# A change to a kernel

A Trainium2 kernel in raw Bass. Each change is traced through the code before it is run; then its result is given, and at the end why.

## The inputs

From the reference program:

~~~python
D_MODEL = 1024
BATCH = 1
SEQ = 512
DEPTH = 2
GRID_W = 64
CTX_LEN = 256
BRANCH_W = D_MODEL // 2
N_BRANCH = 3
M_HEADS = 4
M_DV = BRANCH_W // M_HEADS
M_DQK = M_DV // 2
M_CHUNK = 128
M_INIT = -1e30
POOL_GROUPS = 4
POOL_GC = BRANCH_W // POOL_GROUPS
POOL_WINDOWS = (2, 4, 8, 16)
NA_HEADS = 8
NA_DH = BRANCH_W // NA_HEADS
NA_KH = 8
NA_KW = 16
N_EXPERTS = 16
EXPERT_FF = D_MODEL
EC_FACTOR = 2
ROPE_BASE = 10000.0
RMS_EPS = 1e-6
N_MOD = 6
SPLIT_SIZES = (M_HEADS * M_DQK, M_HEADS * M_DQK, M_HEADS * M_DV, M_HEADS * M_DV, 4 * M_HEADS,
               POOL_GROUPS * POOL_GC, NA_HEADS * NA_DH, NA_HEADS * NA_DH, NA_HEADS * NA_DH,
               N_BRANCH * D_MODEL)
PROJ_W = sum(SPLIT_SIZES)
kernel_name = 'hybrid_mlstm_pool_natten_ecmoe_dit'
_drawn_inputs = setup_inputs
def setup_inputs(seed: int = 0) -> dict:
    key = jax.random.key(seed)
    ks = jax.random.split(key, 20)
    f32 = jnp.float32
    def nrm(k, shape, scale):
        return jax.random.normal(k, shape, f32) * scale
    D = D_MODEL
    lin = jnp.linspace(3.0, 6.0, M_HEADS, dtype=f32)
    gb_base = jnp.zeros((4, M_HEADS), f32).at[1].set(lin).at[3].set(lin)
    return {
        'x': nrm(ks[0], (BATCH, SEQ, D), 1.0),
        'c': nrm(ks[1], (BATCH, D), 1.0),
        'ctx': nrm(ks[2], (BATCH, CTX_LEN, D), 1.0),
        'c_ctx': nrm(ks[3], (D,), 1.0),
        'norm_gain': 1.0 + nrm(ks[4], (DEPTH, 4, D), 0.05),
        'ada_w': nrm(ks[5], (DEPTH, D, N_MOD * D), 0.5 * D ** -0.5),
        'ada_b': nrm(ks[6], (DEPTH, N_MOD * D), 0.02),
        'w_in': nrm(ks[7], (DEPTH, D, PROJ_W), D ** -0.5),
        'mlstm_gate_bias': gb_base[None] + nrm(ks[8], (DEPTH, 4, M_HEADS), 0.1),
        'pool_w': nrm(ks[9], (DEPTH, POOL_GROUPS, POOL_GC, POOL_GC), POOL_GC ** -0.5),
        'pool_scale': 1.0 + nrm(ks[10], (DEPTH, BRANCH_W), 0.1),
        'na_rpb': nrm(ks[11], (DEPTH, NA_HEADS, 2 * NA_KH - 1, 2 * NA_KW - 1), 0.1),
        'w_branch': nrm(ks[12], (DEPTH, N_BRANCH, BRANCH_W, D), BRANCH_W ** -0.5),
        'w_out': nrm(ks[13], (DEPTH, D, D), D ** -0.5),
        'router_w': nrm(ks[14], (DEPTH, D, N_EXPERTS), D ** -0.5),
        'w_gate': nrm(ks[15], (DEPTH, N_EXPERTS, D, EXPERT_FF), D ** -0.5),
        'w_up': nrm(ks[16], (DEPTH, N_EXPERTS, D, EXPERT_FF), D ** -0.5),
        'w_down': nrm(ks[17], (DEPTH, N_EXPERTS, EXPERT_FF, D), EXPERT_FF ** -0.5),
    }
def setup_inputs(seed=0):
    import zlib
    import numpy as np
    out = dict(_drawn_inputs(seed))
    spreads = {}
    factors = {'na_rpb': 3.789}
    for name, (base, spread) in spreads.items():
        noise = np.random.default_rng([zlib.crc32(name.encode()), seed]).standard_normal(out[name].shape)
        drawn = base * np.exp(spread * noise) if base else spread * noise
        out[name] = __import__('jax').numpy.asarray(drawn.astype(out[name].dtype))
    for name, factor in factors.items():
        out[name] = (out[name] * factor).astype(out[name].dtype)
    return out
~~~

## The kernel

This version passes the check below. Parts that the changes do not touch are left out, as marked.

~~~python
import concourse.bass as bass
from concourse import mybir
from contextlib import ExitStack
F32 = mybir.dt.float32
F32R = mybir.dt.float32r
U32 = mybir.dt.uint32
ALU = mybir.AluOpType
ACT = mybir.ActivationFunctionType
AX = mybir.AxisListType
D, S, CTX, DEPTH = 1024, 512, 256, 2
TOK = S + CTX
P = 128
# ... lines 13 to 30 left out
CI, CU, CL, CMF, CMB, CNM, CED, CCOS, CSIN, CSEL = 0, 128, 256, 384, 512, 640, 768, 832, 1088, 1344
# ... lines 32 to 64 left out
def build(nc, A, out):
    ctx = ExitStack()
    with ctx:
# ... lines 68 to 70 left out
        def sem(name):
            if name not in made:
                made[name] = ctx.enter_context(nc.semaphore(name))
            return made[name]
# ... lines 75 to 84 left out
        zone = sb("zone", ZW)
# ... lines 86 to 100 left out
        def cut(area, off, pattern=None, width=None, parts=P, **k):
            ap = area[0:parts, off:off + width]
            return ap.rearrange(pattern, **k) if pattern else ap
# ... lines 104 to 119 left out
        ident = cst[:, CI:CI + P]
# ... lines 121 to 209 left out
        yjunk = cut(zone, 8192, None, 1024)
        xst = [cut(zone, at_, None, 1024) for at_ in (11264, 14336)]
        xT = [cut(zone, at_, "p (k t) -> p k t", 1024, k=KD) for at_ in (7168, 21504)]
        lg4 = [cut(zone, 22528 + P * i, None, P) for i in range(2)]
        xn = cut(zone, 12288, "p (t d) -> p t d", 6144, t=NT)
        junk = cut(zone, 24600, None, 1024)
        affT = cut(zone, 24740, None, S, parts=128)
        tv = cut(zone, 25500, None, 16, parts=128)
        ti = cut(zone, 25600, None, 16, parts=128).bitcast(U32)
        top_v = cut(zone, 25520, None, 64, parts=2 * NE)
        tif = cut(zone, 25680, None, 96, parts=2 * NE)
        idx_f = cut(zone, 25780, None, NE)
        gidx = cut(zone, 25800, None, NE + 2).bitcast(U32)
        icur = cut(zone, 25820, None, 1).bitcast(U32)
        twide = cut(zone, 26100, "p (x g n) -> p x g n", 512, parts=2 * NE, x=2, g=2)
        gval = cut(zone, 25822, "p (g e) -> p g e", 2 * NE, g=2)
        sidx = cut(zone, 25854, "p (g e) -> p g e", 2 * NE, g=2).bitcast(U32)
        gcur = cut(zone, 25886, None, 2)
        iprev = cut(zone, 25888, None, 2).bitcast(U32)
        aexp = cut(zone, 25900, "p (t e) -> p t e", NT * NE, t=NT)
        asum, arec = cut(zone, 26000, None, NT), cut(zone, 26010, None, NT)
        xe = cut(zone, 18432, None, 1024)
        gained_last = [cut(zone, 4096 * i, None, 1024) for i in range(2)]
        gained = [cut(zone, 19456 + 1024 * i, None, 1024) for i in range(2)]
        xeT = cut(zone, 19456, "p (k c) -> p k c", 768, k=KD)
# ... lines 235 to 241 stand in the diff
        idxf, idx1 = cut(zone, 26620, None, NE), cut(zone, 26640, None, 1)
        HOT_BANKS = ((4, 5), (7, 6))
        LAST_PS = (2, 3, 0, 1)
        HELD = ((3, ((zone, 29744, 3), (x_raw, 4096, 1))), (5, ((x_raw, 5120, 1), (zone, 16384, 2), (zone, 27928, 1))))
        PS = [ctx.enter_context(nc.psum_tensor(f"ps{i}", [P, 1024], F32)) for i in range(4)]
        def bank(j):
            return PS[j // 2][:, (j % 2) * 512:(j % 2) * 512 + 512]
        v_dram = [dram(f"v_dram{l}", (S, BW)) for l in range(DEPTH)]
        xn_dram = [dram(f"xn_dram{l}", (TOK, D)) for l in range(DEPTH)]
        x_dram = [dram(f"x_dram{l}", (S, D)) for l in range(DEPTH)]
        moe_dram = [dram("moe_lat", (S, D)), dram("moe_ctx", (CTX, D))]
        mod_dram = dram("mod_dram", (2, D, 2))
        g_dram = [dram(f"g_dram{l}", (D, 2)) for l in range(DEPTH)]
        u_dram = [dram(f"u_dram{l}", (64, P)) for l in range(DEPTH)]
        units, filled = {}, [0] * 6
        def add(key, src, slot, pat, **k):
            filled[slot] += 1
            units[key] = (src, slot, filled[slot], pat, k)
        w_in, ada, wbr, wout = A["w_in"], A["ada_w"], A["w_branch"], A["w_out"]
        def kn512(w, c):
            return w[:, c:c + 512].rearrange("(k p) n -> p k n", p=P)
        def ada_rows2(l, j):
            g, u = j // 4, j % 4
            return ada[l][256 * u:256 * u + 256, 2048 * g:2048 * g + 2048].rearrange("(k p) n -> p k n", p=P)
        ORDER = ((("ada", 0), 0), (("ada", 1), 1), (("ada", 2), 2), (("ada", 3), 3), (("qk", 0), 1), (("qk", 1), 2), (("v", 0), 0),
# ... lines 267 to 292 left out
        SPLITS = [(name, half) for name in ("qk", "v", "o", "kn", "qn", "vn", "pu") for half in HALVES.get(name, (0, 1))] \
            + [(name, q) for q in range(12) for name in ("bg", "wb")]
        NSP = len(SPLITS)
        PER = dict(half=7, h_hi=8, x_back=80, hss=1, hroot=1, m_nd=12, m_qcs=12, logit=6, wa_hi=7, wa_lo=7, x_new=6, x_T=6, xT_a=6, xT_d=6, xst=6, rstx=6, route=6, lg4=6, n3_ss=6, x_tile=6, xn_out=48, pu=4, pw_in=16, rope=4,
                   qk_tr=6, qkT=6, m_s=12, m_qc=12, m_sd=12, m_num=12,
                   m_um=12, m_D=12, m_kv=10, m_vw=10, m_C=10, m_hs=6, mg_mm=24, mg_sg=24, mg_free=24,
                   mg_added=15, unit_done=96, br_hi=16, br_lo=12, gsil=16, hid=17, hid_T=16, hidL=16, icur=17, iprev=16, ig_free=17, xe_T=17, xeT=17, y_T=16,
                   yfm=32, ytm=17, xe_in=288, y_added=512, proj=12, proj_out=12, np=14, np_out=14, oproj=6,
                   osig=6, hfin=6, mT=6, mtr=6, tab_in=256, a_bm=16, a_s=48, a_exp=48, a_max=48, a_tr=48, a_rec=24,
                   a_pT0=24, a_pT1=24, a_pv=24, a_B=12, a_fin=12, pup=4, pin=4, pmap=4, y=6, yss=12)
        def w_ready(s):
            return sem(f"w_ready{s}")
        released = {}
        def n1_dve(l, what, n):
            return 18 * l + {"rstd": n + n // 2 + 1, "xn": n + n // 2 + 2, "scale": 10, "low": 11 + n}[what]
        WA_ORDER = (0, 1, None, 2, 3, 4, 5)
        def wa(l, t):
            return PER["wa_lo"] * l + WA_ORDER.index(t) + 1
        def nt(l):
            return NT if l == 0 else LT
        def TW(l):
            return P * nt(l)
        def streams(l):
            return [(0, 0, S)] + ([(1, S, CTX)] if l == 0 else [])
        def br_hi(b):
            return br_up[:, b] if b < 2 else br_lo[:, 0]
# ... lines 319 to 325 stand in the diff
        GATE_PE = ("gsel", "gsum", "gT", "gbc", "uT")
        GATE_DVE = ("fabs", "lf", "ga", "cm", "gexp", "uS")
        END_PE = ("h_used", "crow_mm", "afftr", "grow0", "grow1", "toptr")
        END_DVE = ("scale2", "acc7", "asub", "aff", "affT", "top", "icur0")
        END_ACT = ("aexp", "growS1")
        def end_pe(l, name):
            return len(END_PE) * l + END_PE.index(name) + 1
        def end_dve(l, name):
            return len(END_DVE) * l + END_DVE.index(name) + 1
        def end_act(l, name):
            return len(END_ACT) * l + END_ACT.index(name) + 1
        def gate_pe(l, name):
            return len(GATE_PE) * l + GATE_PE.index(name) + 1
        def gate_dve(l, name):
            return len(GATE_DVE) * l + GATE_DVE.index(name) + 1
        QK_BANKS, V_BANKS = (0, 1, 2, 3, 4, 5), (6, 0, 1, 2, 3, 4)
        def first_visit(r, c):
            return (FW.index(c) < BWD.index(c)) == (r == 0)
        def scan_outputs(l):
            return [(r, (FW, BWD)[r][st]) for st in range(6) for r in range(2) if (FW, BWD)[r][st] < nt(l)]
        def att_steps(l):
            st = [("L", hg, b, 2 * hg + i) for hg in range(2) for b in range(NB) for i in range(2)]
            if l == 0:
                st += [("C", hg, b, 2 * hg + i) for hg in range(2) for b in range(CT) for i in range(2)]
            return st
# ... lines 351 to 354 left out
        def _(pe):
            mm, tr = nc.tensor.matmul, nc.tensor.transpose
# ... lines 357 to 366 left out
            def rows3(dst, k, kk, t, w, start, stop, n0=0):
                for n, (a, b) in enumerate(((hi_r, w[0]), (hi_r, w[1]), (lo_r, w[0]))):
                    i = mm(dst[:, n0:512], a[:, k, t * P:(t + 1) * P], b[:, kk, n0:512], start=start and n == 0,
                           stop=stop and n == 2)
                return i
            def cols3(dst, k, kk, f, t0, tw, w, start, stop):
                for n, (a, b) in enumerate(((hi_r, w[0]), (hi_r, w[1]), (lo_r, w[0]))):
                    i = mm(dst[:, t0:t0 + tw], b[:, kk, f * P:(f + 1) * P], a[:, k, t0:t0 + tw],
                           start=start and n == 0, stop=stop and n == 2)
                return i
            def ada_unit(l, j, b):
                w = unit((l, "ada", l, j)).rearrange("p (k n) -> p k n", k=2)
                for kk in range(2):
                    k = 2 * (j % 4) + kk
                    for q in range(4):
                        i = mm(bank(b)[32 * q:32 * q + 32, :], csil[:, k, :], w[:, kk, 512 * q:512 * q + 512],
# ... lines 383 to 385 left out
            def ada_columns(l, g, b):
                pe.wait_ge(sem("ada_rows"), 3 * l + g + 1)
                for j in range(4):
                    i = tr(bank(b)[:, j * P:(j + 1) * P], modr[g][:, j, :], ident)
# ... lines 390 to 392 left out
            for l in range(DEPTH):
                first = l == 0
                if first:
                    pe.wait_ge(sem("stage_in"), 80 * DEPTH)
                    for j in range(DEPTH):
                        i = tr(bank(0)[:, j * P:j * P + NP_ROWS], stage[j][0:NP_ROWS, :], ident[0:NP_ROWS, 0:NP_ROWS])
                    i.then_inc(sem("stage_T"), 1)
                    pe.wait_ge(sem("csil"), 1)
                def early_columns(tiles=range(NT)):
                    for t in tiles:
# ... lines 403 to 406 left out
                        for k in range(3):
                            i = tr(PS[k][:, t * P:(t + 1) * P], xn[:, t, k * P:(k + 1) * P], ident)
# ... lines 409 to 419 left out
                for k in range(3, KD):
# ... lines 421 to 424 left out
                    for t in range(NT):
                        i = tr(PS[k % 4][:, t * P:(t + 1) * P], xn[:, t, k * P:(k + 1) * P], ident)
                    i.then_inc(sem("n1_T"), 1)
                def gate_weights():
                    pe.wait_ge(sem("gw_in"), 48 * (l + 1))
                    for n, (src, k) in enumerate([(src, k) for src in (hi_r, lo_r) for k in range(KD)]):
                        q = k % 4
                        for _, t0, tw in both():
                            i = mm(PS[3][32 * q:32 * q + 32, t0:t0 + tw], gw[:, k, :], src[:, k, t0:t0 + tw].bitcast(F32),
                                   start=(n < 4), stop=(n >= 12), skip_group_check=True)
                    i.then_inc(sem("narrow"), 1)
                b7 = bank(7)
                def select_gates():
                    pe.wait_ge(sem("part"), l + 1)
                    for r in range(2):
                        for st in range(6):
                            c = (FW, BWD)[r][st]
                            i = mm(b7[:, r * 48 + st * 8:r * 48 + st * 8 + 8], part[:, c * P:(c + 1) * P],
                                   cst[:, CSEL + 8 * r:CSEL + 8 * r + 8], start=True, stop=True)
                    i.then_inc(sem("gate_pe"), 1)
                def gate_sums():
                    pe.wait_ge(sem("gate_dve"), gate_dve(l, "lf"))
                    mm(b7[:, 96:120], tri_f, lf[:, 0, 0:24], start=True, stop=True)
                    mm(b7[:, 120:144], tri_b, lf[:, 1, 0:24], start=True, stop=True)
                    mm(b7[:, 144:192], ones[:, :], lf[:, :, 0:24], start=True, stop=True).then_inc(sem("gate_pe"), 1)
                def gate_rows():
                    pe.wait_ge(sem("gate_dve"), gate_dve(l, "ga"))
                    tr(b7[0:64, 192:320], ga.rearrange("p r c -> p (r c)"), ident).then_inc(sem("gate_pe"), 1)
                def maxima_back():
                    pe.wait_ge(sem("gate_dve"), gate_dve(l, "cm"))
                    mm(b7[:, 320:384], amx[0:64, 0:1].to_broadcast([64, P]), ident[0:64, 0:64], start=True, stop=True)
                    tr(b7[:, 384:448], cm, ident[0:64, 0:64]).then_inc(sem("gate_pe"), 1)
                def u_rows():
                    pe.wait_ge(sem("gate_dve"), gate_dve(l, "gexp"))
                    tr(b7[0:64, 192:320], ucol.rearrange("p r c -> p (r c)"), ident).then_inc(sem("gate_pe"), 1)
                def qk_turn(j):
# ... lines 461 to 469 left out
                    for x in range(0 if c < nt(l) else 2, 4):
                        i = tr(bank((5, 7)[j % 2])[:, x * P:(x + 1) * P], qk_tm[:, c, x * P:(x + 1) * P], ident)
# ... lines 472 to 508 left out
                def pair_scores(u):
# ... lines 510 to 512 left out
                    for h in range(MH):
                        q0 = 64 * (h % 2)
                        i = mm(bank(4 + h % 2)[:, (h // 2) * P:(h // 2 + 1) * P], kT[q0:q0 + 64, h // 2, c * P:(c + 1) * P],
                               qT[q0:q0 + 64, h // 2, c * P:(c + 1) * P], start=True, stop=True)
                    i.then_inc(sem("m_s"), 1)
                def state_terms(n):
# ... lines 519 to 525 left out
                    for h in range(MH):
                        q0 = 64 * (h % 2)
                        i = mm(bank(2 + h % 2)[:, (h // 2) * 129:(h // 2) * 129 + 129],
# ... lines 529 to 535 left out
                for n in range(12):
                    st, r = n // 2, n % 2
                    c = (FW, BWD)[r][st]
                    if st < 5:
# ... lines 540 to 542 left out
                        for h in range(MH):
                            q0 = 64 * (h % 2)
                            i = mm(bank(6)[q0:q0 + 64, (h // 2) * 129:(h // 2) * 129 + 129],
                                   qk_tm[:, c, 256 + h * 64:256 + h * 64 + 64], vws[n % 2][:, h, :], start=True, stop=True)
                        i.then_inc(sem("m_kv"), 1)
                    if n in steps_out:
# ... lines 549 to 555 left out
                        for h in range(MH):
                            i = mm(bank(h % 2)[:, (h // 2) * 129:(h // 2) * 129 + 129], sdT[u % 2][:, h * P:(h + 1) * P],
# ... lines 558 to 565 left out
                def head_cols(t):
# ... lines 567 to 569 left out
                    for j in range(KB):
                        i = tr(bank(4 + t % 2)[:, j * P:(j + 1) * P], hfin[t % 2][:, j * P:(j + 1) * P], ident)
# ... lines 572 to 625 left out
                def scores(n):
# ... lines 627 to 629 left out
                    for part in ((0, 1) if kind == "L" else (1,)):
                        for q in range(2):
                            q0 = 64 * q
                            sp_ = bank(2 * (n % 2) + q)
                            if part == 0:
                                mm(sp_[:, 0:256], qnL[q0:q0 + 64, f, b, :],
                                   knT[q0:q0 + 64, f, 0:S].rearrange("p (j c) -> p j c", c=GW)[:, :, KSTART[b]:KSTART[b] + KC],
                                   start=True, stop=True)
                            else:
                                qs = qnL[q0:q0 + 64, f, b, :] if kind == "L" else qnC[q0:q0 + 64, f, b * P:(b + 1) * P]
                                mm(sp_[:, 256:512], qs, knT[q0:q0 + 64, f, S:TOK], start=True, stop=True)\
                                    .then_inc(sem("a_s"), 1)
                def turn(n):
                    pe.wait_ge(sem("a_exp"), l * PER["a_exp"] + 2 * n + 2)
                    for q in range(2):
                        if n:
                            pe.wait_ge(sem(f"a_pT{q}"), l * PER[f"a_pT{q}"] + n)
                        for j in lo_cols(n):
                            i = tr(bank(4 + q)[:, j * P:(j + 1) * P], pr[n % 2][q][:, j * P:(j + 1) * P], ident)
                        i.then_inc(sem("a_tr"), 1)
                def values(n):
# ... lines 651 to 658 left out
                    b7 = bank(6 + grp % 2)
                    for j in lo_cols(n):
                        v = vw[grp % 2][:, j, :] if j < 2 else vctx[:, j - 2, :]
                        for q in range(2):
                            h = 2 * f + q
                            mm(b7[64 * q:64 * q + 64, (n % 2) * P:(n % 2 + 1) * P],
# ... lines 665 to 667 left out
                    for q in range(2):
                        x = 2 * (n % 2) + q
                        i = mm(b7[64 * q:64 * q + 64, (2 + n % 2) * P:(3 + n % 2) * P],
                               rrec[:, x:x + 1].to_broadcast([P, 64]), ident, start=True, stop=True)
# ... lines 672 to 723 left out
                for n, gi in enumerate(POOL_ORDER):
# ... lines 725 to 729 left out
                    for _, t0, tw in streams(l):
                        i = mm(PS[2 * (n % 2)][:, t0:t0 + tw], pw[:, gi, :], pin[:, gi, t0:t0 + tw], start=True, stop=True)
# ... lines 732 to 734 left out
                for n in range(3 * KD):
# ... lines 736 to 745 left out
                    for _, t0, tw in streams(l):
                        for k in range(KB):
                            for x, (b, w) in enumerate(((br_hi(bi), wb[0]), (br_hi(bi), wb[1]), (br_lo[:, bi], wb[0]))):
                                i = mm(pb[:, t0:t0 + tw], w[:, k, (f % 2) * P:(f % 2 + 1) * P], b[:, k, t0:t0 + tw],
                                       start=(k == 0 and x == 0), stop=(k == KB - 1 and x == 2))
                    i.then_inc(sem("mg_mm"), 1)
                def out_part(t, j, ks):
                    for k in ks:
                        whi, wlo = [x(j, k // 4).rearrange("p (k n) -> p k n", k=4)[:, k % 4, :] for x in (wo_hi, wo_lo)]
                        for x, (a, b) in enumerate(((hi_r, whi), (hi_r, wlo), (acc_r, whi))):
                            i = mm(PS[t % 2][:, j * 512:(j + 1) * 512], a[:, k, t * P:(t + 1) * P], b,
                                   start=(k == 0 and x == 0), stop=(k == KD - 1 and x == 2))
                    return i
                def x_cols(t):
# ... lines 760 to 763 left out
                    for k in range(KD):
                        i = tr(PS[2][:, k * P:(k + 1) * P], x_sb[:, t, k * P:(k + 1) * P], ident)
                    i.then_inc(sem("x_T"), 1)
                def route(t):
# ... lines 768 to 771 left out
                    for k in range(KD):
                        q = k % 4
                        i = mm(bank(6)[32 * q:32 * q + 32, 0:P], rwA[t // LT][:, k, :], xT[t % 2][:, k, :],
                               start=(k < 4), stop=(k >= 4), skip_group_check=True)
                    i.then_inc(sem("route"), 1)
                def sums(t):
                    pe.wait_ge(sem("lg4"), l * PER["lg4"] + t + 1)
                    mm(bank(7)[:, t * NE:(t + 1) * NE], lg4[t % 2], cst[:, CSEL:CSEL + NE], start=True, stop=True)                        .then_inc(sem("logit"), 1)
                def shift_rows(s):
                    pe.wait_ge(sem("end_dve"), end_dve(l, "scale2"))
                    for k in range(KD):
                        i = mm(bank(0)[:, s * NE:(s + 1) * NE], cS(l, 1)[:, k, s:s + 1].to_broadcast([P, P]), rw[:, k, :],
# ... lines 784 to 827 left out
                for t in range(LT):
                    i = tr(bank(7)[0:2 * NE, t * P:(t + 1) * P], affn[:, t, :], ident)
                i.then_inc(sem("end_pe"), 1)
                pe.wait_ge(sem("end_dve"), end_dve(l, "affT"))
                for s in range(2):
                    for k in range(KD):
                        i = mm(PS[2 + s][:, k * P:(k + 1) * P], cG[1][:, k, s:s + 1].to_broadcast([P, P]), ident,
# ... lines 835 to 838 left out
                pair = ident[0:2 * NE, 0:2 * NE]
                tr(bank(1)[0:ns, 0:2 * NE], tif[:, 0:ns], pair)
                for x in range(2):
                    for g in range(len(SETS[l])):
                        c = (1 + 2 * x + g) * 2 * NE
                        i = tr(bank(1)[:, c:c + 2 * NE], twide[:, x, g, :], pair)
                i.then_inc(sem("end_pe"), 1)
                def rows_of(k):
                    if near_rows(l):
                        return xe[0:ns, 512 * (k // 4) + k % 4:512 * (k // 4) + 512:4]
                    return xe[0:ns, k * P:(k + 1) * P]
                def gather_T(e, add_):
                    pe.wait_ge(sem("xe_in"), l * PER["xe_in"] + 16 * e + 16 * (1 + add_))
                    pe.sem_inc(sem("turn"), 1)
                    for k in range(KD):
                        i = tr(PS[0][:, k * 128:k * 128 + ns], rows_of(k), ident[0:ns, 0:ns])
                    i.then_inc(sem("xe_T"), 1)
                gather_T(0, 0)
                pe.wait_ge(sem("early_in"), 32 * (l + 1))
                pe.wait_ge(sem("end_act"), end_act(l, "growS1"))
                def in_half(s, gi):
                    w = slot_ap(s).rearrange("p (k n) -> p k n", k=4)
                    _, c0, M, G, _ = SETS[l][gi]
                    W = D // G
                    for k in range(4 * (s % 2), 4 * (s % 2) + 4):
                        for j in range(G):
                            i = mm(bank(((2, 4), (3, 5))[s // 2][gi])[j * M:(j + 1) * M, 0:W], xeT[:, k, c0:c0 + M],
                                   w[:, k % 4, j * W:(j + 1) * W], start=(k == 0), stop=(k == KD - 1))
                    return i
                def out_half(s, gi):
                    w = slot_ap(s).rearrange("p (k n) -> p k n", k=4)
                    _, _, M, G, _ = SETS[l][gi]
                    W = D // G
# ... lines 872 to 878 stand in the diff
                    pe.wait_ge(sem("oh_add"), 4 * e + (t + 1))
                    pe.sem_inc(sem("turn"), 1)
                    for j in range(2):
                        i = mm(bank(HOT_BANKS[t % 2][j]), oh[64 * j:64 * j + 64, t * P:(t + 1) * P],
                               ytm[64 * j:64 * j + 64, 0:512], start=True, stop=True)
                    i.then_inc(sem("oh_mm"), 1)
                with pe.Fori(0, NE) as e:
                    pe.wait_ge(sem("xeT"), l * PER["xeT"] + e + 1)
                    for s in (0, 2):
                        if s == 2:
                            pe.wait_ge(sem("ytm"), l * PER["ytm"] + e + 1)
                            pe.sem_inc(sem("turn"), 1)
                            if not first:
                                pe.wait_ge(sem("oh"), e + 1)
                                pe.sem_inc(sem("turn"), 1)
                        for half in range(2):
                            if not first and s == 2:
                                place(e, 2 * half)
                                place(e, 2 * half + 1)
                            pe.wait_ge(w_ready(s + half), e * 16 + 16 * (moe_base[l][s + half] + 1))
                            pe.sem_inc(sem("turn"), 1)
                            i = in_half(s + half, 0)
                            if not first:
                                i.then_inc(sem("unit_done"), 1)
                        if first:
                            i.then_inc(sem(("gate_L", "up_L")[s // 2]), 1)
                            for half in range(2):
                                in_half(s + half, 1).then_inc(sem("unit_done"), 1)
                    pe.wait_ge(sem("hid"), l * PER["hid"] + e + 2)
                    if not first:
                        pe.wait_ge(sem("oh_add"), 4 * e + 6)
                        pe.sem_inc(sem("turn"), 1)
                    for b in range(4):
                        i = tr(bank(6)[:, b * P:(b + 1) * P], hidm[:, b:512:4] if near_rows(l) else hidm[:, b * P:(b + 1) * P], ident)
                    i.then_inc(sem("hid_T"), 1)
                    gather_T(e, 1)
# ... lines 915 to 922 stand in the diff
                    for s in (4, 5):
                        pe.wait_ge(w_ready(s), e * 16 + 16 * (moe_base[l][s] + 1))
                        pe.sem_inc(sem("turn"), 1)
                        i = out_half(s, 0)
                        if not first:
                            i.then_inc(sem("unit_done"), 1)
                    if first:
                        pe.wait_ge(sem("hidC"), e + 1)
                        pe.sem_inc(sem("turn"), 1)
                        for s in (4, 5):
                            out_half(s, 1).then_inc(sem("unit_done"), 1)
                if not first:
                    pe.wait_ge(sem("oh_add"), 4 * NE + 2)
                    pe.wait_ge(sem("xeT"), l * PER["xeT"] + NE + 1)
                    for t in range(LT):
                        if t == 3:
                            pe.wait_ge(sem("ytm"), l * PER["ytm"] + NE + 1)
                        for j in range(2):
                            mm(PS[LAST_PS[t]][:, 512 * j:512 * j + 512], ident, xn[:, t, 512 * j:512 * j + 512], start=True, stop=False)
                        if t == 0:
                            pe.wait_ge(sem("ytm"), l * PER["ytm"] + NE + 1)
                            pe.wait_ge(sem("oh"), NE + 1)
                        for j in range(2):
                            i = mm(PS[LAST_PS[t]][:, 512 * j:512 * j + 512], oh[64 * j:64 * j + 64, t * P:(t + 1) * P],
                                   ytm[64 * j:64 * j + 64, 0:512], start=False, stop=True)
                        i.then_inc(sem("y_last"), 1)
        @block.scalar
        def _(act):
# ... lines 951 to 972 left out
            for l in range(DEPTH):
# ... lines 974 to 1190 left out
                for n, gi in enumerate(POOL_ORDER):
                    act.wait_ge(sem("pmap"), l * PER["pmap"] + n + 1)
                    A_(brT[:, 1, gi, 0:TW(l)], PS[2 * (n % 2)][:, 0:TW(l)], ACT.Copy, scale=pcol[l][:, 96 + gi:97 + gi])\
# ... lines 1194 to 1287 left out
                def act_expert(e):
# ... lines 1289 to 1299 left out
                    A_(hidL.rearrange("p b g m -> p (b g m)"), bank(6), ACT.Copy).then_inc(sem("hidL"), 1)
# ... lines 1301 to 1335 left out
        def _(dve):
# ... lines 1337 to 1386 left out
            for l in range(DEPTH):
# ... lines 1388 to 1433 left out
                b7 = bank(7)
                g4 = gates.rearrange("p (r c x) -> p r c x", r=2, c=NT)
                link(V.tensor_tensor(g4, b7[:, 0:96].rearrange("p (r c x) -> p r c x", r=2, c=NT),
# ... lines 1437 to 1448 left out
                gb = b7[:, 96:144].rearrange("p (r c) -> p r c", r=2)
# ... lines 1450 to 1453 left out
                link(V.tensor_copy(gTs, b7[0:64, 192:320]))
# ... lines 1455 to 1459 left out
                link(V.tensor_copy(amax.rearrange("p r c -> p (r c)"), b7[:, 320:384]))
                for r in range(2):
                    for h in range(MH):
                        V.tensor_tensor_scan(mprev[:, r, 4 + h:24:4], amax[:, r, h:20:4], b7[:, 144 + 24 * r + h:144 + 24 * r + 20:4],
# ... lines 1464 to 1467 left out
                V.tensor_tensor(a24[3], a24[0], b7[:, 384:448].rearrange("p (r c) -> p r c", r=2)[:, :, 0:24], ALU.max)
# ... lines 1469 to 1475 left out
                V.tensor_copy(uS, b7[0:64, 192:320]).then_inc(sem("gate_dve"), 1)
# ... lines 1477 to 1617 left out
                for n, gi in enumerate(POOL_ORDER):
                    w = WINDOWS[gi]
                    dve.wait_ge(sem("pu"), l * PER["pu"] + n + 1)
                    src, dst, step = pu, pA, 1
                    while step < w:
                        link(V.tensor_tensor(dst[:, gi, 0:PADW + 1 - 2 * step], src[:, gi, 0:PADW + 1 - 2 * step],
                                             src[:, gi, step:PADW + 1 - step], ALU.add))
                        src, dst, step = dst, (pB, pA)[dst is pB], 2 * step
                    for _, base, cnt in [(0, LCOL, S)] + ([(1, CCOL, CTX)] if first else []):
                        for side, p0 in enumerate((base, base + cnt - 8)):
                            e0 = CED + gi * 16 + side * 8
                            lo = p0 - w // 2
                            V.tensor_tensor(src[:, gi, lo:lo + 8], src[:, gi, lo:lo + 8], cst[:, e0:e0 + 8], ALU.mult)
                    dve.drain()
                    for _, base, t0, cnt in [(0, LCOL, 0, S)] + ([(1, CCOL, S, CTX)] if first else []):
                        lo = base - w // 2
                        i = V.scalar_tensor_tensor(pin[:, gi, t0:t0 + cnt], src[:, gi, lo:lo + cnt], 1.0 / w,
                                                   pu[:, gi, base:base + cnt], ALU.mult, ALU.subtract)
# ... lines 1636 to 1758 left out
                ns = nslot[l]
                for s, c0, M, _, _ in SETS[l]:
                    i = V.tensor_scalar(idx_f[c0:c0 + M, :], bank(1)[c0:c0 + M, NE * s:NE * s + NE], float(S * s), None, ALU.add)
                link(i)
                V.tensor_copy(gidx[0:ns, 0:NE], idx_f[0:ns, :])
                V.tensor_copy(gidx[0:ns, NE:NE + 2], bank(1)[0:ns, 0:2])
                for g in range(len(SETS[l])):
                    V.tensor_copy(gval[:, g, :], bank(1)[:, 32 + 48 * g:48 + 48 * g])
                    i = V.tensor_copy(sidx[:, g, :] if first else idxf, bank(1)[:, 96 + 48 * g:112 + 48 * g])
                link(i)
                V.tensor_copy(icur[0:ns, :], gidx[0:ns, 0:1]).then_inc(sem("end_dve"), 1)
                eA, eS = (mxA, mxS) if near_rows(l) else (cA[1], cS(l, 1))
                def modulate(tag_e):
                    ps = PS[0][:, :].rearrange("p (k c) -> p k c", k=KD)
                    for s, c0, cw in [(0, 0, 64)] + ([(1, 64, 32)] if first else []):
                        V.tensor_tensor(xeT[:, :, c0:c0 + cw], ps[:, :, c0:c0 + cw],
                                        eA[:, :, s:s + 1].to_broadcast([P, KD, cw]), ALU.mult)
                    dve.drain()
                    for s, c0, cw in [(0, 0, 64)] + ([(1, 64, 32)] if first else []):
                        i = V.tensor_tensor(xeT[:, :, c0:c0 + cw], xeT[:, :, c0:c0 + cw],
                                            eS[:, :, s:s + 1].to_broadcast([P, KD, cw]), ALU.add)
                    i.then_inc(sem("xeT"), 1)
                dve.drain().then_inc(sem("hid"), 1)
                if first:
                    dve.drain().then_inc(sem("hid_c"), 1)
# ... lines 1784 to 1790 stand in the diff
                    for j in range(2):
                        i = V.tensor_tensor(xn[:, t, 512 * j:512 * j + 512], xn[:, t, 512 * j:512 * j + 512],
                                            bank(HOT_BANKS[t % 2][j]), ALU.add)
                    i.then_inc(sem("oh_add"), 1)
                if not first:
                    for x in range(2):
                        dve.wait_ge(sem(f"xn_out{x}"), l * PER["xn_out"] + 8 * nt(l))
                    V.memset(xn[:, 0:LT, :], 0.0)
                    V.memset(ytm[:, 0:512], 0.0)
                    V.memset(oh, 0.0)
                    dve.drain().then_inc(sem("oh"), 1)
                    dve.drain().then_inc(sem("oh_add"), 2)
                    dve.wait_ge(sem("fills_in"), 16 * NT + 16)
                with dve.Fori(0, NE) as e:
                    ng = len(SETS[l])
                    if first:
                        dve.wait_ge(sem("ig_free"), e + 1)
                        V.tensor_copy(gcur[:, 0:ng], gval[:, 0:ng, bass.ds(e, 1)].rearrange("p g o -> p (g o)"))
                        V.tensor_copy(iprev[:, 0:ng], sidx[:, 0:ng, bass.ds(e, 1)].rearrange("p g o -> p (g o)"))\
                            .then_inc(sem("iprev"), 1)
                    else:
                        dve.wait_ge(sem("ytm"), l * PER["ytm"] + e + 1)
                        V.tensor_copy(gcur[:, 0:1], gval[:, 0, bass.ds(e, 1)]).then_inc(sem("iprev"), 1)
                        for t in range(LT):
                            placed(e, t)
                        V.tensor_copy(idx1, idxf[:, bass.ds(e, 1)])
                        dve.drain()
                        V.tensor_scalar(oh, iota, idx1, None, ALU.is_equal).then_inc(sem("oh"), 1)
                    if first:
                        dve.wait_ge(sem("up_L"), e + 1)
                    else:
                        dve.wait_ge(sem("unit_done"), l * PER["unit_done"] + 6 * e + 4)
                    dve.wait_ge(sem("gsil"), l * PER["gsil"] + e + 1)
                    V.tensor_tensor(hidm[:, 0:512], gsil[:, 0:512], bank(3), ALU.mult).then_inc(sem("hid"), 1)
                    if first:
                        dve.wait_ge(sem("unit_done"), 6 * e + 4)
                        dve.wait_ge(sem("gsil_c"), e + 1)
# ... lines 1828 to 1834 stand in the diff
                if not first:
                    dve.wait_ge(sem("end_act"), end_act(l, "growS1"))
                    for t in range(LT):
                        dve.wait_ge(sem("last_sq"), t + 1)
                        V.tensor_tensor(gained_last[t % 2], PS[LAST_PS[t]][:, :], grow[:, 0, :], ALU.mult)
                        dve.wait_ge(sem("n3_ss"), l * PER["n3_ss"] + t + 1)
                        link(V.reciprocal(rstd[:, t:t + 1], ss[:, t:t + 1]))
                        V.scalar_tensor_tensor(x_sb[:, t, :], gained_last[t % 2], rstd[:, t:t + 1], x_sb[:, t, :],
                                               ALU.mult, ALU.add).then_inc(sem("x_tile"), 1)
        @block.gpsimd
        def _(pool):
            G = nc.gpsimd
            def split(l, h, parts=1):
                slot = units[(l,) + SPLITS[h]][1]
                if h < 2:
                    pool.wait_ge(w_ready(slot), 16 * units[(l,) + SPLITS[h]][2])
                    G.tensor_copy(unit_hi(slot, ring_r), unit_lo(slot)).then_inc(sem("p_hi"), 1)
                    pool.wait_ge(sem("p_hi"), 2 * l + h + 1)
                else:
                    pool.wait_ge(sem("w_hi"), l * (NSP - 2) + h - 1)
                w = 2048 // parts
                for x in range(parts):
                    i = G.tensor_tensor(unit_lo(slot, ring_r)[:, x * w:x * w + w], unit_lo(slot)[:, x * w:x * w + w],
                                        unit_hi(slot, ring_r)[:, x * w:x * w + w].bitcast(F32), ALU.subtract)
                i.then_inc(sem("w_lo"), 1)
            pool.wait_ge(sem("const_in"), 16)
            for l in range(DEPTH):
# ... lines 1862 to 1917 left out
                                            .to_broadcast([P, ROWS, KC]), ALU.add)
                    i.then_inc(sem("a_bm"), 1)
                split(l, 13)
                split(l, 14)
                pool.wait_ge(sem("a_pv"), l * PER["a_pv"] + len(att_steps(l)))
                pool.dma_start(pw, A["pool_w"][l].rearrange("g p n -> p g n")).then_inc(sem("pw_in"), 16)
                def split_branch(q):
                    pool.wait_ge(sem("w_hi"), l * (NSP - 2) + SPLITS.index(("wb", q)) - 1)
                    G.tensor_tensor(branch_w(q, False, ring_r), branch_w(q, False), branch_w(q, True, ring_r).bitcast(F32), ALU.subtract)\
                        .then_inc(sem("w_lo"), 1)
                split_branch(0)
                for n in range(3 * KD):
                    bi, f, q = n // KD, n % KD, n // 2
                    if f % 2 == 0 and q < 11:
                        split(l, SPLITS.index(("bg", q + 1)))
                        split_branch(q + 1)
                    if bi and n < 3 * KD - 1:
                        pool.wait_ge(sem("mg_free"), l * PER["mg_free"] + n + 1)
                        G.tensor_tensor(acc[:, f, 0:TW(l)], acc[:, f, 0:TW(l)], sg[f % 2][:, 0:TW(l)], ALU.add)\
                            .then_inc(sem("mg_added"), 1)
                    if n in (19, 21):
                        h = n // 21
                        pool.wait_ge(sem("br_hi"), l * PER["br_hi"] + 13 + h)
                        G.tensor_tensor(wo_lo(0, h), wo_lo(0, h, False), wo_hi(0, h).bitcast(F32), ALU.subtract)\
                            .then_inc(sem("wo_lo0"), 1)
                if near_rows(l):
# ... lines 1944 to 1950 stand in the diff
                for t in range(nt(l)):
                    pool.wait_ge(sem("xst"), l * PER["xst"] + t + 1)
                    pool.dma_start(xn_dram[l][t * P:(t + 1) * P, :], xst[t % 2]).then_inc(sem(f"xn_out{t % 2}"), 16)
                ns = nslot[l]
                for x in range(2):
                    pool.wait_ge(sem(f"xn_out{x}"), l * PER["xn_out"] + 8 * nt(l))
                pool.wait_ge(sem("end_dve"), end_dve(l, "icur0"))
                if first:
                    pool.wait_ge(sem("fills_in"), 16 * NT)
                def gather():
                    G.indirect_dma_start(xe[0:ns, :], None, xn_dram[l][0:TW(l), :],
                                         bass.IndirectOffsetOnAxis(ap=icur[0:ns, 0:1], axis=0)).then_inc(sem("xe_in"), 16)
                gather()
                if first:
                    pool.drain().then_inc(sem("ig_free"), 1)
                pool.wait_ge(sem("icur"), l * PER["icur"] + 1)
                gather()
                with pool.Fori(0, NE) as e:
                    pool.wait_ge(sem("icur"), l * PER["icur"] + e + 2)
                    pool.sem_inc(sem("turn"), 1)
                    gather()
                    if first:
                        pool.wait_ge(sem("iprev"), e + 1)
                        pool.wait_ge(sem("ytm"), e + 2)
                        pool.sem_inc(sem("turn"), 1)
                        for g, (_, _, M, parts, c) in enumerate(SETS[l]):
# ... lines 1977 to 1986 left out
        def _(sp):
# ... lines 1988 to 1996 left out
            for l in range(DEPTH):
# ... lines 1998 to 2067 left out
                def rows_src(src):
                    return src.rearrange("o (p k) n -> p (o k) n", p=P) if near_rows(l) else src.rearrange("o (k p) n -> p (o k) n", p=P)
# ... lines 2070 to 2075 left out
                def expert_unit(e, s):
                    w, c = exp_src[s]
                    src = w[l][bass.ds(e, 1), c:c + 512, :]
                    if near_rows(l):
                        sp.dma_start(slot_ap(s), src.rearrange("o (p k) n -> p (o k n)", p=P)).then_inc(w_ready(s), 16)
                    else:
                        sp.dma_start(slot_ap(s).rearrange("p (k n) -> p k n", k=4),
                                     src.rearrange("o (k p) n -> p (o k) n", p=P)).then_inc(w_ready(s), 16)
                def hold(n):
                    at_ = 0
                    e, parts = HELD[n]
                    src = rows_src(A["w_down"][l][e:e + 1, 512:1024, :])
                    for area, o, rows in parts:
                        sp.dma_start(area[:, o:o + 1024 * rows].rearrange("p (k n) -> p k n", k=rows), src[:, at_:at_ + rows, :])\
                            .then_inc(sem("held_in"), 16)
                        at_ += rows
                if l > 0:
                    hold(0)
                for s in range(6):
                    if s < 3:
                        sp.wait_ge(sem(last[s][0]), last[s][1])
                    elif s == 4:
                        for x in range(2):
                            sp.wait_ge(sem(f"xn_out{x}"), l * PER["xn_out"] + 8 * nt(l))
                        sp.wait_ge(sem("logit"), l * PER["logit"] + nt(l))
                        if l > 0:
                            hold(1)
                        sp.wait_ge(sem("xe_in"), l * PER["xe_in"] + 16)
                    if s in (0, 2):
                        w = exp_src[s][0]
                        sp.dma_start(slot_ap(s)[:, 0:2048].rearrange("p (k n) -> p k n", k=2),
# ... lines 2107 to 2113 stand in the diff
                        sp.wait_ge(sem("unit_done"), l * PER["unit_done"] + 6 * e + (s - 5))
                        sp.sem_inc(sem("turn"), 1)
                        expert_unit(e, s)
                if l == 0:
                    with sp.Fori(1, NE) as e:
                        refill(e)
                else:
                    at_e = 1
                    for held, _ in HELD:
                        with sp.Fori(at_e, held) as e:
                            refill(e)
                        refill(held, 5)
                        at_e = held + 1
                    with sp.Fori(at_e, NE) as e:
                        refill(e)
                for s in range(6):
                    last[s] = ("unit_done", l * PER["unit_done"] + 6 * NE - 5 + s)
                if l + 1 < DEPTH:
                    for j in range(3):
                        load((l + 1, "ada", l + 1, j))
                if l == 0:
                    for t in range(nt(l)):
                        if t % LT == 0:
                            sp.wait_ge(sem(("y_lat", "y_ctx")[t // LT]), 16 * NE)
                        sp.dma_start(xn[:, t, :], moe_dram[t // LT][t % LT * P:(t % LT + 1) * P, :]).then_inc(sem(f"moe_in{t}"), 16)
# ... lines 2139 to 2170 left out
~~~

## The check

Each version is built for the chip and then run in the instruction-level simulator with its race detector on. The run must end, and the outputs must be finite and agree with the reference within bounds. A version can fail by a data race, a semaphore race, a deadlock, NaN or inf, wrong values, a read of memory that it has not written, or a refusal by the build. The simulator fills memory that was never written with NaN and refuses most reads of bytes that still belong to an earlier tile.

## Change 1, to the kernel above

~~~diff
--- before.py
+++ after.py
@@ -235,7 +235,7 @@
         gsil = cut(zone, 20224, None, 768)
         hidm = cut(zone, 20992, None, 768)
         hidL = cut(zone, 21760, "p (b g m) -> p b g m", 512, b=4, g=2)
-        hidC = cut(zone, 22272, "p (b g m) -> p b g m", 256, b=2, g=4)
+        hidC = cut(zone, 22272, "p (b h m) -> p b h m", 256, b=4, h=2)
         ytm = cut(zone, 22528, None, 768)
         oh = cut(zone, 23296, None, S)
         iota = cut(zone, 28976, None, S)
@@ -319,7 +319,7 @@
         def both():
             return [(0, 0, S), (1, S, CTX)]
         def near_rows(l):
-            return l > 0
+            return l >= 0
         SETS = [[(0, 0, 64, 2, 0), (1, 64, 32, 4, 512)], [(0, 0, 64, 2, 0)]]
         nslot = [96, 64]
         FW, BWD = [4, 5, 0, 1, 2, 3], [5, 4, 3, 2, 1, 0]
@@ -872,7 +872,7 @@
                     for k in range(4 * (s % 2), 4 * (s % 2) + 4):
                         for j in range(G):
                             i = mm(bank((3, 5)[gi])[j * M:(j + 1) * M, 0:W],
-                                   hidL[:, k % 4, k // 4, :] if gi == 0 else hidC[:, k % 2, k // 2, :],
+                                   hidL[:, k % 4, k // 4, :] if gi == 0 else hidC[:, k % 4, k // 4, :],
                                    w[:, k % 4, j * W:(j + 1) * W], start=(k == 0), stop=(k == KD - 1))
                     return i
                 def place(e, t):
@@ -915,8 +915,10 @@
                     if first:
                         pe.wait_ge(sem("hid_c"), e + 2)
                         pe.sem_inc(sem("turn"), 1)
-                        for b in range(2):
-                            i = tr(bank(7)[:, b * P:(b + 1) * P], hidm[:, 512 + b * P:512 + (b + 1) * P], ident)
+                        for b in range(4):
+                            for g in range(2):
+                                i = mm(bank(7)[64 * g:64 * g + 64, b * P:(b + 1) * P], hidm[:, 512 + b:768:4], ident,
+                                       start=True, stop=True)
                         i.then_inc(sem("hid_Tc"), 1)
                     pe.wait_ge(sem("hidL"), l * PER["hidL"] + e + 1)
                     pe.sem_inc(sem("turn"), 1)
@@ -1784,7 +1786,7 @@
                 dve.wait_ge(sem("xe_T"), l * PER["xe_T"] + 1)
                 V.tensor_copy(icur[0:ns, :], gidx[0:ns, 1:2]).then_inc(sem("icur"), 1)
                 if near_rows(l):
-                    dve.wait_ge(sem("mod_out"), 64)
+                    dve.wait_ge(sem("mod_out"), 64 * l + 64)
                 modulate(0)
                 def placed(e, t):
                     dve.wait_ge(sem("oh_mm"), 4 * e + (t + 1))
@@ -1828,7 +1830,9 @@
                         V.tensor_tensor(hidm[:, 512:768], gsil[:, 512:768], bank(5)[:, 0:256], ALU.mult)\
                             .then_inc(sem("hid_c"), 1)
                         dve.wait_ge(sem("hid_Tc"), e + 1)
-                        V.tensor_copy(hidC.rearrange("p b g m -> p (b g m)"), bank(7)[:, 0:256]).then_inc(sem("hidC"), 1)
+                        b7 = bank(7).rearrange("p (b h g m) -> p b h g m", b=4, h=2, g=2)
+                        V.tensor_copy(hidC[0:64], b7[0:64, :, :, 0, :])
+                        V.tensor_copy(hidC[64:128], b7[64:128, :, :, 1, :]).then_inc(sem("hidC"), 1)
                     dve.wait_ge(sem("xe_T"), l * PER["xe_T"] + e + 2)
                     V.tensor_copy(icur[0:ns, :], gidx[0:ns, bass.ds(e + 2, 1)]).then_inc(sem("icur"), 1)
                     modulate(e)
@@ -1944,7 +1948,7 @@
                     pool.wait_ge(sem("end_dve"), end_dve(l, "scale2"))
                     for i, src in enumerate((cA[1], cS(l, 1))):
                         pool.dma_start(mod_dram[i].rearrange("(k p) s -> p k s", p=P), src).then_inc(sem("mod_out"), 16)
-                    pool.wait_ge(sem("mod_out"), 32)
+                    pool.wait_ge(sem("mod_out"), 64 * l + 32)
                     for i, dst in enumerate((mxA, mxS)):
                         pool.dma_start(dst.rearrange("p (h k) s -> p h (k s)", h=2),
                                        mod_dram[i].rearrange("(h p k) s -> p h (k s)", h=2, p=P)).then_inc(sem("mod_out"), 16)
@@ -2107,7 +2111,7 @@
                                      rows_src(w[l][0:1, 0:512, :])[:, 0:2, :]).then_inc(w_ready(s), 16)
                     else:
                         expert_unit(0, s)
-                if near_rows(l):
+                if l > 0:
                     sp.dma_start(iota, A["iota"]).then_inc(sem("fills_in"), 16)
                 def refill(e, n=6):
                     for s in range(n):
~~~

### Trace

1. The hunks, in order.
   - `hidC` keeps offset 22272 and width 256. Its view goes from (b=2, g=4, m=32) to (b=4, h=2, m=32).
   - `near_rows(l)` becomes true for layer 0 as well.
   - `out_half` indexes `hidC[:, k % 4, k // 4, :]`.
   - The PE's two context transposes into bank 7 become eight matmuls against `ident`.
   - DVE's `mod_out` wait becomes 64·l+64.
   - DVE's single `hidC` copy becomes two half-partition copies of a 5-D view of bank 7.
   - Pool's `mod_out` wait becomes 64·l+32.
   - SP's `iota` load is gated by `l > 0`.

2. Width of the new `hidC`: 256/(4·2) gives m=32, so the region stays 22272..22527, just below `ytm` at 22528. The footprint does not move.

3. Does layer 0 get matching row orders for the input side? SP's `expert_unit` now loads `"o (p k) n -> p (o k n)"`, so partition p, index k holds row c+4p+k of a 512-row block. The pieces for s in (0, 2) use `rows_src(...)[:, 0:2, :]`, which has the same order for k=0,1 and still posts 16 to `w_ready`. The other two k come under `early_in`, whose lines are left out.
   `rows_of(k)` picks `xe[0:ns, 512*(k//4)+k%4 : ... : 4]`. For k=0 these are features 0,4,…,508; for k=5, 513,517,…,1021; for k=7, 515,…,1023. Each has 128 elements and ns=96 rows, into `PS[0][:, k*128:k*128+96]`. Partition p, k then holds feature 512·(k//4)+4p+k%4, which is the row of the weights.

4. Are the modulation factors in that order? `mod_dram[i].rearrange("(h p k) s -> p h (k s)", h=2, p=P)` has k=4, giving feature 512h+4p+k at (p, h, k), with both s columns. `modulate` takes s=0 for columns 0:64 and s=1 for 64:96. The store `"(k p) s -> p k s"` places natural feature order in DRAM, with both s columns. Consistent.

5. Latent hidden side: `hidm[:, b:512:4]` transposed gives bank 6 column b·128+64g+m at partition p = feature 512g+4p+b. `hidL[:, k%4, k//4, :]` pairs it with weight row 512·(k//4)+4p+k%4. Closed.

6. Context hidden side. M=32 and G=4 give W=256, so `hidm` partition 32j+m, column 512+col, holds hidden feature 256j+col. The stationary `hidm[:, 512+b:768:4]` has 64 columns (b=0: 512..764; b=3: 515..767). The product with `ident` gives out[p', 32j+m] = feature 256j+4p'+b, written at `bank(7)[64g:64g+64, b*128:(b+1)*128]` for both g.
   The needed feature at p=64g+p' is 512h+4p+b = 256(2h+g)+4p'+b, so j=2h+g. The view `"p (b h g m)"` with 4,2,2 leaves m=32, column 128b+64h+32g+m = 128b+32j+m. DVE takes g index 0 for partitions 0:64 and 1 for 64:128. For p=64, b=0, h=1: j=3, feature 768, and 512+256=768. For p=127, b=3, h=1: j=3, p'=63, feature 768+252+3=1023. `out_half` with k=7 reads `[:, 3, 1, :]`, matching row 512+4·127+3=1023.

7. Are the eight matmuls legal and intact in PSUM? Stationary is 128×64, moving is 128×128 fp32, and output starts at partition 0 or 64. The bank ends at 4·128=512 columns, exactly 2 KiB. Each has `start=True`, which the Trainium skill on PSUM says clears only bits over bank × written quadrants, not data, so earlier b columns survive. No group accumulates. The two g write different quadrants through different column tiles of full 128-row matmuls; the PSUM page permits column tiles in one bank on disjoint partitions.

8. Does bank 7 collide with another user? Its earlier layer-0 use is the `PS[2 + s]` rows; PE waits `end_act(l, "growS1")` before the loop. The affinity transposes there precede `affT`, which PE also waited for. `HOT_BANKS` touches bank 7 only when not first.
   Inside the loop, PE at e waits `hid_c` ≥ e+2. The initial drain gives 1, and the e-th product adds one. At e=0 it needs the first product; at e=8, value 10; at e=15, value 17. That product follows DVE's copies of e-1 on the same queue, and PE also waited `hidC` ≥ e for them at the end of e-1.

9. Could the first copy be unfinished when `hidC` is posted by the second? The Trainium skill's PSUM page calls VectorE's queue strict FIFO, and its Vector page says the next operation does not start until the pipe empties, though that is no same-engine visibility fence. A held instruction starts only after earlier ones finish: the second copy reads and writes start quadrant 2, the first quadrant 0, so it is held. Its completion therefore covers the first. Neither copy reads the other's output.
   The next writes of `hidC` at e+1 come after `hid_Tc` e+2, issued by PE behind the previous context `out_half`; PE completes matmuls in order. That closes the overwrite.

10. `b7` is rebound inside DVE's loop. At l=1 `b7 = bank(7)` runs again before `g4`, so the stale five-axis view is not used.

11. `mod_out` by hand. Layer 0: two stores reach 32, pool waits 32, two loads reach 64, DVE waits 64. Layer 1: stores reach 96 = 64+32, loads reach 128 = 64+64. Can layer-1 stores begin before layer-0 loads end? Pool waits `end_dve(1, "scale2")`, posted by DVE after its own wait for 64. That also keeps new `mxA`/`mxS` loads behind layer-0 `modulate`. Closed.

12. Can pool's added block stall layer 0? It waits `scale2`, the first of `END_DVE`, and its own DMAs, before the `xst` stores. Its position is the one layer 1 uses. The producer of `scale2` lies in omitted lines, as do the addresses of `mxA` and `mxS`; no printed layer-0 access names them elsewhere.

13. `fills_in`: with `l > 0` the iota adds 16 once, in layer 1. Pool's layer-0 wait of 16·NT is unaffected, and DVE's 16·NT+16 is met in layer 1 only. Layer 0 reads no `iota`.

14. The riskiest access is the context `hidC` rebuild through both halves of bank 7; the index identity j=2h+g and the waits on `hid_c`, `hid_Tc` and `hidC` close it. The remaining doubt is the unseen placement of `mxA`/`mxS` in layer 0. The forecast is a pass.

Verdict before the run: it passes the check (chance of passing: 82 in 100).

### Result

The version passed the check.

## Why change 1 passed

A near version failed with a data race:

~~~text
RaceCondition: Single-core race (core 0)
READ(zone) without proper synchronization with prior op WRITE(zone) that updates fills_in to 128, but this READ only waited on fills_in >= 112. The prior op is SDMA packets on HWDGE queue of SP (qSPDynamicHW) engines 0,1,2,3,4,5,6,7,8,9,10,11,12,13,14,15 (#407 on engine 0).
Prior Instruction I-13385 :  SP DMACopy out=[dt.float32@zone_set+28976:[[32816, 128], [1, 512]]] in=[dt.float32@in_iota_set:[[512, 128], [1, 512]]] queue=qSPDynamicHW mode=Copy oob_is_err=True cce_op=AluOpType.bypass single_packet=False ant_dge_precooked=True  update:S[fills_in]+=16
[cut]
~~~

From that version to this one:

~~~diff
--- before.py
+++ after.py
@@ -2112,5 +2112,5 @@
                     else:
                         expert_unit(0, s)
-                if near_rows(l):
+                if l > 0:
                     sp.dma_start(iota, A["iota"]).then_inc(sem("fills_in"), 16)
                 def refill(e, n=6):
~~~

The change makes `near_rows(l)` true in both layers, so every gate that uses it also opens in layer 0. The one that the near version got wrong is SP's load of `iota`. DVE waits for it with `dve.wait_ge(sem("fills_in"), 16 * NT + 16)`. The message gives that threshold as 112, so NT is 6: 96 from the other fills and 16 from one `iota` load. The wait is sound only if exactly one `iota` load is counted, the layer-1 one. `if l > 0:` before `sp.dma_start(iota, A["iota"])` ensures that.

The near version kept `if near_rows(l):` there. Layer 0 then loaded `iota` too and took the count to 112, so the layer-1 load ended at 128. DVE's wait for 112 could be met before the layer-1 write landed. The message says so: the write to `zone_set+28976`, which is `iota`, updates `fills_in` to 128, while the read waited only for 112. The reader is not named; likely it is `V.tensor_scalar(oh, iota, idx1, None, ALU.is_equal)`.

The rule comes from the message and code: a wait must reach the count that the guarded write produces. The passing version also moves the `mod_out` counts per layer (64·l+32, 64·l+64), and its `hidC` layout agrees with its matmuls. No chip run is shown.

The trace in hindsight. The forecast was right. Step 13 decided it: with `l > 0` the `iota` load adds 16 once, in layer 1, so the wait of 16·NT+16 = 112 can be met only once it has landed. That is the count the near version broke. Steps 6, 9 and 11 recount correctly: feature 1023 at p=127, the second copy held behind the first, `mod_out` 32, 64, 96, 128. 

Step 14 named the `hidC` rebuild as riskiest; the near run shows the `fills_in` gate was also a place to fail, and step 13 had closed it. Steps 3 and 12 rested on left-out lines: the `early_in` pieces, the producer of `scale2` and the addresses of `mxA` and `mxS`. The result settles those doubts for the simulator only.

To carry over. When a predicate is widened to another layer, list every DMA it gates and recount the semaphore each one increments, against every wait with a fixed threshold on that semaphore.
